# A change to a kernel

A Trainium2 kernel in raw Bass. Each change is traced through the code before it is run; then its result is given, and at the end why.

## The inputs

From the reference program:

~~~python
D_MODEL = 1024
BATCH = 1
SEQ = 256
DEPTH = 2
D_CONV_A = 512
CONV_A_WIDTH = 3
D_CONV_B = 512
CONV_B_WIDTH = 31
N_HEADS = 16
HEAD_DIM = 64
D_ATTN = N_HEADS * HEAD_DIM
BLOCK_Q = 128
N_GROUPS = 4
EXPERTS_PER_GROUP = 8
N_EXPERTS = N_GROUPS * EXPERTS_PER_GROUP
TOP_K = 2
D_EXPERT = 512
ROW_CHUNK = 256
LN_EPS = 1e-5
DEEPNORM_ALPHA = (2 * DEPTH) ** 0.25
DEEPNORM_BETA = (8 * DEPTH) ** -0.25
N_EVEN = (DEPTH + 1) // 2
N_ODD = DEPTH // 2
D_IN_EVEN = 3 * D_CONV_A + 2 * D_CONV_B
D_MIX_EVEN = D_CONV_A + D_CONV_B
RMS_EPS = 1e-6
ROPE_THETA = 500000.0
SSD_HEAD_DIM = 64
SSD_D_INNER = D_MODEL
SSD_HEADS = SSD_D_INNER // SSD_HEAD_DIM
SSD_GROUPS = 4
SSD_D_STATE = 128
SSD_CONV = 4
SSD_CHUNK = 256
SSD_CONV_DIM = SSD_D_INNER + 2 * SSD_GROUPS * SSD_D_STATE
DIL_PAIRS = ((128, 1), (512, 4), (2048, 16))
DIL_HEAD_DIM = 64
DIL_HEADS_PER_GROUP = 8
DIL_HEADS = DIL_HEADS_PER_GROUP * len(DIL_PAIRS)
DIL_QKV = DIL_HEADS * DIL_HEAD_DIM
MOBA_HEAD_DIM = 64
def setup_inputs(seed=0):
    out = dict(first_inputs(seed))
    for name, value in second_inputs(seed + 1).items():
        if name != "x":
            out[name + "_2"] = value
    return out
def setup_inputs(seed=0):
    import zlib
    import numpy as np
    out = dict(_drawn_inputs(seed))
    spreads = {}
    factors = {'even_conv_b_bias': 3.97,
     'even_norm_b_b': 7.411,
     'router_group_b': 8.0,
     'router_expert_b': 6.291,
     'even_conv_b_2': 6.188,
     'even_q_norm_2': 8.0,
     'even_k_norm_2': 8.0,
     'odd_norm_w_2': 5.751,
     'odd_q_norm_2': 8.0,
     'odd_k_norm_2': 8.0}
    for name, (base, spread) in spreads.items():
        noise = np.random.default_rng([zlib.crc32(name.encode()), seed]).standard_normal(out[name].shape)
        drawn = base * np.exp(spread * noise) if base else spread * noise
        out[name] = jnp.asarray(drawn.astype(out[name].dtype))
    for name, factor in factors.items():
        out[name] = (out[name] * factor).astype(out[name].dtype)
    return out
~~~

## The kernel

This version passes the check below. Parts that the changes do not touch are left out, as marked.

~~~python
from contextlib import ExitStack
import numpy as np
import concourse.bass as bass
from concourse import mybir
F32 = mybir.dt.float32
I32 = mybir.dt.int32
ALU = mybir.AluOpType
ACT = mybir.ActivationFunctionType
AX = mybir.AxisListType.X
P = 128
TOK = 256
D = 1024
# ... lines 13 to 79 left out
def constants(c):
# ... lines 81 to 93 left out
    put("iota", np.broadcast_to(SEAT + np.arange(SLOTS), (P, SLOTS)))
    put("rev8", np.broadcast_to(8 - np.arange(8), (P, 8)))
    put("rev4", np.broadcast_to(4 - np.arange(4), (P, 4)))
# ... lines 97 to 125 left out
def build(nc, a, out, first=0, last=5):
# ... lines 127 to 155 left out
    with ctx:
# ... lines 157 to 159 left out
        def sem(name):
            if name not in sems:
                sems[name] = ctx.enter_context(nc.semaphore(name))
            return sems[name]
# ... lines 164 to 166 left out
        spare_w = sb("spare", SLOT_WORDS)
# ... lines 168 to 243 left out
        class Steps:
            def __init__(self, eng, name):
                self.eng, self.sem, self.n = eng, sem(name), 0
            def add(self, ins):
                ins.then_inc(self.sem, 1)
                self.n += 1
            def settle(self):
                if self.n:
                    self.eng.wait_ge(self.sem, self.n)
            def settle_but(self, n):
                self.eng.wait_ge(self.sem, self.n - n)
            def run(self, ins):
                self.add(ins)
                self.settle()
# ... lines 258 to 261 left out
        assert r.at <= SCRATCH
        r = Region(SCRATCH)
        cv_gpad = r(4 * (TOK + CONV_B - 1), "p (m t) -> p m t", m=4)
        cv_sig = r(4 * TOK)
        cv_apad = r(4 * (TOK + CONV_A - 1), "p (m t) -> p m t", m=4)
        r = Region(SCRATCH + 2 * SLOT_WORDS)
        cv_a = r(4 * TOK, "p (m t) -> p m t", m=4)
        cv_y = r(4 * TOK, "p (m t) -> p m t", m=4)
        cv_g = r(4 * TOK, "p (m t) -> p m t", m=4)
        r = Region()
        pick = r(2 * P, "p (t e s) -> p t e s", t=2, e=QUAD)
        xg = r(KT * P, "p (k s) -> p k s", k=KT)
        sg = r(2 * P, "p (b c) -> p b c", b=2)
        hid = r(2 * P, "p (b c) -> p b c", b=2)
        eights = [hid.rearrange("p b c -> p (b c)")[:, 64 * n:64 * n + 64]
                  .rearrange("p (t g j) -> p t g j", t=2, g=4) for n in range(4)]
        hidT = r(QUAD * P, "p (e c) -> p e c", e=QUAD)
        yg = r(D)
        assert r.at == SCRATCH
        others = {SPARE: spare_w[:, :], TABLED: con[:, EARLY:EARLY + SLOT_WORDS]}
        extra_words = [others[j] if j in others else r(SLOT_WORDS) for j in EXTRA]
        extra = [w.rearrange("p (k n) -> p k n", k=4) for w in extra_words]
        pick_w = root_w[:, 0:2 * P].rearrange("p (t e s) -> p t e s", t=2, e=QUAD)
        back = root_w[:, 2 * P:2 * P + TOK]
        r = Region()
        sk_mixT = r(KT * TOK, "p (k t) -> p k t", k=KT)
        sk_a = [r(2 * HEAD_COLS, "p (h c) -> p h c", h=2)]
        r = Region(SCRATCH)
        sk_qk = r(2 * KT * TOK, "p (k t) -> p k t", k=2 * KT)
        sk_v = r(2 * D, "p (t c) -> p t c", t=2)
        sk_z = r(4 * HEAD_COLS, "p (b h c) -> p b h c", b=2, h=2)
        r = Region(SCRATCH + 2 * SLOT_WORDS)
        sk_l, sk_sp = (r(4 * HEAD_COLS, "p (b h c) -> p b h c", b=2, h=2) for _ in range(2))
        sk_a.append(r(2 * HEAD_COLS, "p (h c) -> p h c", h=2))
        xa = arena[:, 0:16 * TOK].rearrange("p (m t) -> p m t", m=16)
        mixT12 = arena[:, 0:12 * TOK].rearrange("p (k t) -> p k t", k=12)
        r = Region(4096)
        ss_z = r(8 * TOK, "p (m t) -> p m t", m=8)
        ss_pad = r(2 * 4 * (TOK + 3), "p (b m t) -> p b m t", b=2, m=4)
        ss_x = r(2 * D, "p (t c) -> p t c", t=2)
        ss_cb = r(4 * HEAD_COLS, "p (g c) -> p g c", g=4)
        ss_arg = r(2 * HEAD_COLS, "p (b c) -> p b c", b=2)
        ss_m = r(4 * HEAD_COLS, "p (b c) -> p b c", b=4)
        ss_csT = r(TOK)
        ss_sq = r(2 * TOK, "p (b t) -> p b t", b=2)
        ss_rope = r(512)
        ss_s = con[:, TABLE_WORDS:TABLE_WORDS + 256]
# ... lines 309 to 314 stand in the diff
        def rope_words(n):
            words = ss_rope if n == 0 and SSD in on else arena[:, 4096 + D:4096 + D + 512]
            return words.rearrange("p (n t h j) -> p n t h j", n=4, t=2, h=8)
        r = Region(6144)
        at_qk = r(2 * D, "p (t c) -> p t c", t=2)
        r = Region(6144 + 2 * 4 * (TOK + 3))
        at_qkT = r(KT * TOK, "p (k t) -> p k t", k=KT)
        at_o_words = r(4 * D)
        at_oT = at_o_words[:, 0:3 * D].rearrange("p (g k t) -> p g k t", g=3, k=4)
        at_g4 = at_o_words[:, 3 * D:4 * D].rearrange("p (k t) -> p k t", k=4)
        at_g5 = at_o_words[:, 2 * D:4 * D].rearrange("p (k t) -> p k t", k=8)
        ss_root = [at_o_words[:, (q + 1) * D:(q + 2) * D] for q in range(3)]
        at_p = ln_w[:, 0:2 * HEAD_COLS].rearrange("p (h c) -> p h c", h=2)
        at_sm = ln_w[:, 2 * HEAD_COLS:4 * HEAD_COLS].rearrange("p (h c) -> p h c", h=2)
        at_stat = ln_w[:, 4 * HEAD_COLS:]
        at_h = at_qk
        at_wx = [arena[:, 4096 + n * D:4096 + (n + 1) * D].rearrange("p (t c) -> p t c", t=2)
                 for n in range(2)]
        junk = at_qkT.rearrange("p k t -> p (k t)").rearrange("p (t c) -> p t c", t=2)
        if sevens:
            free = [slots[(seq[late] + LATE_RING + n) % RING] for n in range(3)]
            w_sum = [free[n // 4][:, (n % 4) * D:(n % 4 + 1) * D]
                     .rearrange("p (k n) -> p k n", k=4) for n in range(W_SUMS)]
            x_sum = [free[2][:, 2 * D + n * 512:2 * D + (n + 1) * 512]
                     .rearrange("p (k t) -> p k t", k=4) for n in range(4)]
        kept_at = CONST["from_on"][0]
        kept = [con[:, kept_at + n * TOK:kept_at + (n + 1) * TOK] for n in range(3)]
        def seven_bank(g):
            if SSD in on and g < base[SSD] + 9:
                return 6
            return {0: 4, 1: 6, 2: 4}.get(g - base[MOBA], 0) if MOBA in on else 0
        def x_sums_set(g):
            if SSD not in on:
                return 0
            return 2 if g >= base[SSD] + 19 else int(g >= base[SSD] + 9)
        def x_sums_no(g):
            return (0, 7, 17)[x_sums_set(g)]
        def added_no(g):
            return seven_no[g] + 5 + 4 * x_sums_set(g)
        def proj_no(g):
            for n, (stage, c) in enumerate(((SSD, 6), (SSD, 9), (SSD, 12), (MOBA, 0), (MOBA, 4))):
                if stage in on and 0 <= g - base[stage] - c < 3:
                    return taken(g_no(n)) + g - base[stage] - c + 1
        def seven_out(g):
            n = proj_no(g)
            grp = max(q for q in range(5 if SSD in on else 2) if taken(q) < n)
            kind = n - taken(grp) - 1
# ... lines 362 to 370 left out
        at_nmx = stat(96, 16, t=2)
# ... lines 372 to 379 left out
        def g_no(n):
            return n if SSD in on else n - 3
# ... lines 382 to 386 left out
        def gain_of(grp, w):
            return C("gain4" if grp < g_no(3) else "gain5")[:, w:w + 1]
        def qk_turn(n):
            return f"qk{n if SSD in on else n + 3}"
# ... lines 391 to 474 left out
                                    sp.dma_start(slots[j % RING], expert_chunk(layer, i, j))\
                                        .then_inc(sem(f"m{layer}_more_in"), 16)
                    sp.wait_ge(sem(f"m{layer}_more_over"), 1)
            def small_loads():
                late = LATE_CONV if first == CONV else slice(EARLY, TABLE_WORDS)
                for words in (slice(P, EARLY), late):
                    sp.dma_start(con[:, words], a["tables"][:, words]).then_inc(const_in, 16)
            def late_tables(words):
                sp.dma_start(con[:, words], a["tables"][:, words]).then_inc(sem("late_in"), 16)
            if first != CONV:
                small_loads()
            for stage in on:
                if stage in (MOE0, MOE1):
                    experts(stage, stage // 2)
                else:
                    for n, src in enumerate(streamed(stage)):
                        if stage == CONV and n == 0:
                            for (k0, k1), name in zip(PIECES, ("w_in0", "piece_in", "late_in")):
                                words = slice(512 * k0, 512 * k1)
                                sp.dma_start(slots[0][:, words], src[:, words])\
                                    .then_inc(sem(name), 16)
                            continue
                        if stage == CONV and n == 2:
                            small_loads()
                        if stage == STICK and n == 2 and first < STICK:
                            late_tables(LATE_STICK)
                        elif stage == SSD and n == 2 and first < SSD:
                            late_tables(LATE_SSD)
                        load(base[stage] + n, src)
            sp.wait_ge(x_ready[0], len(on))
            sp.dma_start(out_v[:, 0, :], x[:, 0, :]).then_inc(sem("out_stored"), 16)
            if MOBA in on:
                sp.wait_ge(sem("x_half"), 2 * sum(n < SSD for n in on) + 1)
            else:
                sp.wait_ge(x_ready[1], len(on))
            sp.dma_start(out_v[:, 1, 0:512], x[:, 1, 0:512]).then_inc(sem("out_stored"), 16)
            sp.wait_ge(x_ready[1], len(on))
            sp.dma_start(out_v[:, 1, 512:], x[:, 1, 512:]).then_inc(sem("out_stored"), 16)
            sp.wait_ge(sem("out_stored"), 48)
        @block.gpsimd
        def _(pool):
            step = Steps(pool, "pool_step")
            def rotate(grp, gains):
                mul = ALU.mult
                for w in range(2):
                    pool.wait_ge(sem("head_y"), 2 * grp + w + 1)
                    v, y, u = head_v[:, w], head_y[:, w], head_w[:, w]
# ... lines 522 to 537 stand in the diff
                    x1, x2 = qk[:, :, :, 0:8], qk[:, :, :, 8:16]
                    order = "_by_parity" if by_parity(grp) else ""
                    cos, sin = (C(n + order).rearrange("p (t j) -> p t j", t=2).unsqueeze(2)
                                .broadcast_to([P, 2, 8, 8]) for n in ("cos", "sin"))
                    part = rope_words(grp)
                    for n, (a_, f) in enumerate(((x1, cos), (x2, sin), (x2, cos), (x1, sin))):
                        step.add(pool.tensor_tensor(part[:, n], a_, f, mul))
                    step.settle()
                    step.add(pool.tensor_tensor(x1, part[:, 0], part[:, 1], ALU.subtract))
                    step.add(pool.tensor_tensor(x2, part[:, 2], part[:, 3], ALU.add))
                    step.settle()
                    pool.sem_inc(sem("at_qk"), 1)
            def sums_by_parity():
                low, high = slice(0, 4), slice(4, 8)
                even, odd = xT_parity[:, :, 0, :], xT_parity[:, :, 1, :]
                pool.wait_ge(sem("product"), 6 * 2 + 5)
                pool.wait_ge(sem("added"), 7)
                for n, (a_, b_, op) in enumerate(((odd[:, low], odd[:, high], ALU.add),
                                                  (x_sum[0], even[:, low], ALU.subtract),
                                                  (even[:, high], x_sum[1], ALU.subtract),
                                                  (even[:, low], odd[:, low], ALU.subtract))):
                    if n in (1, 2):
                        pool.wait_ge(sem("added"), 7 + n)
                    pool.tensor_tensor(x_sum[n], a_, b_, op).then_inc(sem("added"), 1)
            pool.wait_ge(const_in, 32)
            for n, stage in enumerate(on):
                if stage in (CONV, STICK):
                    if n:
                        for t in range(2):
                            pool.wait_ge(x_ready[t], n)
                    for k, v in enumerate((a["ln_mix_g"], a["ln_mix_b"])):
                        pool.dma_start(lnr[:, k, :], v[stage // 2:stage // 2 + 1, :]
                                       .broadcast_to([P, D])).then_inc(ln_in, 16)
                gains = C("qk4") if stage == SSD else C("qk5")
                if stage == SSD:
                    if first < SSD:
                        pool.wait_ge(sem("late_in"), 16 * ((first == CONV) + (first < STICK) + 1))
                    rotate(0, gains)
                    sums_by_parity()
                    rotate(1, gains)
                    rotate(2, gains)
                if stage == MOBA:
                    rotate(g_no(3), gains)
                    rotate(g_no(4), gains)
        @block.tensor
        def _(pe):
            def transposes(name, src, ready=lambda t, kk: None, tiles=(0, 1), at=range(4)):
# ... lines 585 to 692 left out
            def norm_rows(layer, which):
                for j in range(4):
                    r = 8 * layer + 4 * which + j
                    ins = pe.matmul(ps[:, 4 + 2 * which + j // 2, (j % 2) * TOK:(j % 2 + 1) * TOK],
                                    ident[0:16, r:r + 1].broadcast_to([16, P]),
# ... lines 698 to 1158 left out
            def attention(grp, ahead, extra=None, opening=False, fills=None, turned=None):
# ... lines 1160 to 1182 left out
                def fill():
                    if fills:
                        fills.pop(0)()
                    elif parts:
                        some(shares.pop(0))
                    elif begun:
                        half(*begun.pop(), 0, range(2, KT))
                    elif units:
                        half(*units.pop(0), 0)
                    elif extra:
                        extra.pop(0)()
# ... lines 1194 to 1203 left out
                        k = at_qkT[p0:p0 + 64, 4 + h // 2, :]
                        pe.matmul(ps[:, b, 0:P], q[:, 0:P], k[:, 0:P], start=True, stop=True)
                        if by_parity(grp):
                            ins = pe.matmul(ps[:, b, P:TOK], q[:, P:TOK], k[:, P:TOK],
                                            start=True, stop=True)
                            continue
                        ins = pe.matmul(ps[:, b, P:HEAD_COLS], q[:, P:TOK], k, start=True,
                                        stop=True)
                    ins.then_inc(sem("at_scored"), 1)
                def turn_p(pr):
                    n = 4 * grp + pr
                    pe.wait_ge(sem("at_p"), 4 * (n + 1))
                    if n:
                        pe.wait_ge(sem("at_pT_moved"), 2 * n)
                    for hh in range(2):
                        for c in range(2 if by_parity(grp) else 3):
                            ins = pe.transpose(ps[:, 4 + hh, c * P:(c + 1) * P],
                                               at_p[:, hh, c * P:(c + 1) * P], ident)
                    ins.then_inc(sem("at_turned"), 1)
                def mix(pr):
                    n = 4 * grp + pr
                    pe.wait_ge(sem("at_pT_moved"), 2 * (n + 1))
                    if grp and pr % 2 == 0:
                        pe.wait_ge(sem("at_o_moved"), 2 * grp - 1 + pr // 2)
                    b, c = 6 + pr // 2, (pr % 2) * TOK
                    for first_tile in (True, False):
                        for hh in range(2):
                            h, w = 2 * pr + hh, at_pT[:, hh, :]
                            o = ps[64 * hh:64 * hh + 64, b, c:c + TOK]
                            if by_parity(grp):
                                t = 0 if first_tile else 1
                                ins = pe.matmul(o[:, t * P:(t + 1) * P],
                                                at_v[:, t, h * 64:(h + 1) * 64],
                                                w[:, t * P:(t + 1) * P], start=True, stop=True)
                            elif first_tile:
                                pe.matmul(o, at_v[:, 0, h * 64:(h + 1) * 64], w[:, 0:TOK],
                                          start=True, stop=False, skip_group_check=True)
                            else:
                                ins = pe.matmul(o[:, P:], at_v[:, 1, h * 64:(h + 1) * 64],
                                                w[:, TOK:HEAD_COLS], start=False, stop=True,
                                                skip_group_check=True)
                    ins.then_inc(sem("at_mixed"), 1)
                for pr in range(4):
                    scores(pr)
                    fill()
                    if pr:
                        mix(pr - 1)
                    elif opening:
                        pe.wait_ge(sem("at_proj"), taken_up)
                    turn_p(pr)
                if by_parity(grp) and grp == BY_PARITY[-1]:
                    stats_back()
                fill()
                mix(3)
                fill()
            def ssd_dilated():
                g = base[SSD]
                def ready(t, kk):
                    pe.wait_ge(sem(f"h_ready{t}"), kk + 1)
                if MOE1 in on:
                    keep_warm(5)
                transposes("h4", at_h, ready, (0,))
                transposes("h4", at_h, ready, (1,))
                wait_T("h4")
                channels(g, 4)
                channels(g + 1, 6)
                dw = C("dt_w").rearrange("p (k n) -> p k n", k=KT)
                if first < SSD:
                    pe.wait_ge(sem("late_in"), 16 * ((first == CONV) + (first < STICK) + 1))
                for t in range(2):
                    for k in range(KT):
                        ins = pe.matmul(ps[:, 0, t * 16:(t + 1) * 16], xT[:, k, t * P:(t + 1) * P],
                                        dw[:, k, :], start=(k == 0), stop=(k == KT - 1))
                ins.then_inc(sem("ss_dt"), 1)
                for c in (2, 3):
                    pe.wait_ge(sem("ss_taken"), 8 * (c - 1))
                    channels(g + c, 4 + 2 * (c % 2))
                pe.wait_ge(sem("ss_a"), 2)
                av = dt_v[5]
                pe.matmul(ps[:, 1, 0:16], C("upto"), av[:, 0, :], start=True, stop=True)
                pe.matmul(ps[:, 1, 16:32], ones, av[:, 0, :], start=True, stop=False)
                pe.matmul(ps[:, 1, 16:32], C("upto"), av[:, 1, :], start=False, stop=True)
                for t, sums in enumerate((C("upto"), ones)):
                    for p0 in (0, 64):
                        pe.matmul(ps[p0:p0 + 16, 1, 64 + t * P:64 + (t + 1) * P], av[:, 0, :],
                                  sums, start=(t == 0), stop=(t == 0), skip_group_check=True)
                for p0 in (0, 64):
                    ins = pe.matmul(ps[p0:p0 + 16, 1, 64 + P:64 + TOK], av[:, 1, :], C("upto"),
                                    start=False, stop=True, skip_group_check=True)
                ins.then_inc(sem("ss_cs"), 1)
                def turn_x(u):
                    pe.wait_ge(sem("ss_silu"), 4 * (u % 2 + 1))
                    if u >= 2:
                        pe.wait_ge(sem("ss_x"), u - 1)
                    for j in range(4):
                        ins = pe.transpose(bank(2 + u % 2)[:, j * P:(j + 1) * P],
                                           xa[:, 4 * (u % 2) + j, (u // 2) * P:(u // 2 + 1) * P],
                                           ident)
                    ins.then_inc(sem("ss_turned"), 1)
                pe.wait_ge(sem("ss_taken"), 8 * 3)
                channels(g + 4, 4)
                turn_x(0)
# ... lines 1306 to 1321 left out
                def run_sum(h):
# ... lines 1323 to 1327 left out
                    pe.matmul(ps[:, 4 + h % 2, 0:TOK],
                              ident[p0:p0 + 16, p0 + h:p0 + h + 1].broadcast_to([16, P]),
# ... lines 1330 to 1383 left out
                pe.wait_ge(sem("at_pT_moved"), 24)
# ... lines 1385 to 1392 left out
            def block_attention():
# ... lines 1394 to 1407 left out
                attention(g_no(3), [(kind, g + 4 + n) for n, kind in enumerate("qkv")],
# ... lines 1409 to 1417 left out
                def early():
                    arrive(pe, g + 8)
                    pe.wait_ge(sem("at_masked"), 4 * (g_no(4) + 1))
                    pe.wait_ge(sem("at_mixT"), no + 1)
                    output_tile(g + 8, 2, mixT12, 0, 1)
                attention(g_no(4), [], turned=first_weights,
# ... lines 1424 to 1428 left out
                pe.wait_ge(sem("at_pT_moved"), 8 * (g_no(4) + 1))
# ... lines 1430 to 1442 left out
        def _(act):
# ... lines 1444 to 1449 left out
            def move_T(name, dst, scale=1.0, banks=None, order=range(4), moved=moved_T,
                       at=range(4)):
                for b in banks or (0, 1):
                    act.wait_ge(transposed, 4 * turn[name] + order.index(b) + 1)
                    kk = b % 2
                    act.activation(dst[:, 4 * kk:4 * kk + 4, (b // 2) * P:(b // 2 + 1) * P],
                                   bank(at[b]).rearrange("p (k c) -> p k c", k=4), ACT.Copy,
                                   scale=scale).then_inc(moved, 1)
            def done(g):
                act.wait_ge(chunk_done, g + 1)
            def root(n, at=0):
# ... lines 1461 to 1463 left out
                step.run(act.activation(y, root_w[:, at:at + n], ACT.Ln, scale=-2.0))
                act.activation(y, y, ACT.Exp, scale=-0.5).then_inc(sem("norm_act"), 1)
            def two_banks(b):
                return ps[:, b:b + 2, :]
            def conv_mixers():
# ... lines 1469 to 1479 left out
                for m in (2, 3):
                    act.activation(cv_g[:, m, :], cv_gpad[:, m, 0:TOK], ACT.Identity,
                                   bias=C("conv_bb")[:, m:m + 1], scale=taps[:, m, 0:1])\
# ... lines 1483 to 1488 left out
                for m in range(4):
                    act.activation(cv_y[:, m, :], cv_apad[:, m, 0:TOK], ACT.Copy,
                                   scale=taps[:, m, 0:1]).then_inc(sem("cv_act_out"), 1)
# ... lines 1492 to 1495 left out
                for m in range(4):
                    act.activation(cv_mixT[:, 4 + m, :], cv_g[:, m, :], ACT.Silu,
                                   bias=C("norm_b")[:, m:m + 1], scale=C("norm_g")[:, m:m + 1])\
# ... lines 1499 to 1569 left out
            def stick_breaking():
                g = base[STICK]
                if turned_raw:
                    for t in range(2):
                        roots[0] += 1
                        act.wait_ge(sem("norm_dve"), roots[0])
                        act.activation(x[:, t, 512:], bank(2 * t + 1), ACT.Identity,
                                       bias=shift[:, t, 0:1], scale=rstd[:, t, 0:1])\
                            .then_inc(sem("norm_act"), 1)
                    cols = C("ffn_cols")
                    for b in (0, 2):
                        act.wait_ge(transposed, 4 * turn["x2"] + b + 1)
                        for k in range(4):
                            ins = act.activation(
                                xT[:, k, (b // 2) * P:(b // 2 + 1) * P],
                                bank(b)[:, k * P:(k + 1) * P], ACT.Identity,
                                bias=cols[:, KT + k:KT + k + 1], scale=cols[:, k:k + 1])
# ... lines 1587 to 1589 left out
                def take(c):
# ... lines 1591 to 1596 left out
                    else:
                        m = KT * kind + 4 * half
                        ins = act.activation(
                            sk_qk[:, m:m + 4].rearrange("p (b m) t -> p b (m t)", b=2),
                            two_banks(b), ACT.Copy, scale=1.0 if kind else 0.125)
                    ins.then_inc(sem("sk_taken"), 1)
                def log_part(pr):
                    act.wait_ge(sem("sk_az"), pr + 1)
                    step.run(act.activation(sk_l[:, pr % 2], sk_l[:, pr % 2], ACT.Exp,
                                            scale=-1.0))
# ... lines 1607 to 1624 left out
                    act.wait_ge(sem("sk_o"), n + 1)
                    c = (n % 2) * TOK
                    act.activation(sk_mixT[:, n, :], ps[:, 3, c:c + TOK], ACT.Copy)\
                        .then_inc(sem("sk_oT"), 1)
                root(1, 0)
                if MOE1 not in on:
                    root(1, 1)
            def take(kind, g, b=0):
                act.wait_ge(chunk_done, g + 1)
                act.activation(gate_T(kind).rearrange("p (b m) t -> p b (m t)", b=2),
                               two_banks(b), ACT.Silu).then_inc(sem("at_proj"), 1)
            def keep(g, n):
                c, b = seven_no[g], seven_bank(g)
                act.wait_ge(sem("product"), 6 * c + n + 1)
                if n == 0 and proj_no(g) > 1:
                    act.wait_ge(sem("at_proj"), proj_no(g) - 1)
                act.activation(kept[n], ps[:, b + (n == 1), 0:TOK], ACT.Copy)\
                    .then_inc(sem("kept"), 1)
            def squared(grp, kind):
                w = 512 * (kind == "k")
                act.wait_ge(sem("at_proj"), taken(grp) + (kind == "k") + 1)
                if grp or kind == "k":
                    act.wait_ge(sem("head_v"), 2 * grp + (kind == "k"))
                act.activation(sq_words(grp).rearrange("p (t c) -> p t c", t=2),
                               at_qk[:, :, w:w + 512], ACT.Square).then_inc(sem("at_sq"), 1)
            def gate_T(kind):
                return {"gate4": at_g4, "gate5": at_g5[:, 0:4], "gate6": at_g5[:, 4:8]}[kind]
            def head_root(grp, kind):
                w = int(kind == "k")
                act.wait_ge(sem("head_v"), 2 * grp + w + 1)
                step.run(act.activation(head_y[:, w], head_v[:, w], ACT.Ln))
                act.activation(head_y[:, w], head_y[:, w], ACT.Exp, scale=-0.5)\
                    .then_inc(sem("head_y"), 1)
            def attention(grp, out_g, ahead, between=lambda pr: None, late=False):
                if grp in (0, g_no(3)):
                    move_T(qk_turn(grp), at_qkT, gain_of(grp, 0), (0, 2), at=qk_banks(grp))
                else:
                    move_T(qk_turn(grp), at_qkT, gain_of(grp, 0), (2, 0), (2, 3, 0, 1), at=qk_banks(grp))
                cols = TOK if by_parity(grp) else HEAD_COLS
                def exps(pr):
                    n = 4 * grp + pr
                    act.wait_ge(sem("at_max"), n + 1)
                    if n:
                        act.wait_ge(sem("at_turned"), n)
                    for hh in range(2):
                        for t in range(2):
                            h = 2 * pr + hh
# ... lines 1672 to 1677 stand in the diff
                    n = 4 * grp + pr
                    act.wait_ge(sem("at_turned"), n + 1)
                    if n:
                        act.wait_ge(sem("at_mixed"), n)
                    act.activation(at_pT[:, 0, 0:cols], ps[:, 4, 0:cols], ACT.Copy)\
                        .then_inc(sem("at_pT_moved"), 1)
                if len(ahead) == 1:
                    exps(0)
                    move_pT(0)
                    exps(1)
                    if not late:
                        take(*ahead[0])
                    move_pT(1)
                    exps(2)
                    move_pT(2)
                    exps(3)
                    if late:
                        take(*ahead[0])
                    move_pT(3)
                    return
                q, k, v = (g for kind, g in ahead)
                keep(q, 0)
                keep(q, 1)
                exps(0)
                keep(q, 2)
                move_pT(0)
                between(0)
                exps(1)
                move_pT(1)
                between(1)
                squared(grp + 1, "q")
                keep(k, 0)
                exps(2)
                keep(k, 1)
                head_root(grp + 1, "q")
                keep(k, 2)
                move_pT(2)
                exps(3)
                squared(grp + 1, "k")
                move_pT(3)
                keep(v, 0)
                head_root(grp + 1, "k")
                keep(v, 1)
                keep(v, 2)
            def spread(grp):
                act.activation(at_wx[grp % 2].rearrange("p t (h d) -> p (t h) d", d=64),
                               at_wt[:, grp].rearrange("p t h -> p (t h)").unsqueeze(2)
                               .broadcast_to([P, 16, 64]), ACT.Copy).then_inc(sem("at_wx"), 1)
# ... lines 1726 to 1731 left out
            def move_scaled(name, column, moved=moved_T):
                act.wait_ge(transposed, 4 * turn[name] + 2)
                for k in range(4):
                    ins = act.activation(xT[:, 4 + k, 0:P], bank(1)[:, k * P:(k + 1) * P], ACT.Copy,
                                         scale=column[:, 4 + k:5 + k])
                ins.then_inc(moved, 1)
            def ssd_dilated():
# ... lines 1739 to 1743 left out
                def soft_dt():
                    act.wait_ge(sem("ss_a"), 1)
                    step.run(act.activation(dt_v[2], dt_v[1], ACT.Exp, scale=-1.0))
                    act.activation(dt_v[3], dt_v[2], ACT.Ln, bias=ones[:, 0:1])\
                        .then_inc(sem("ss_soft"), 1)
                    act.activation(dt_v[4][:, 0, :], C("a_log"), ACT.Exp).then_inc(sem("ss_soft"), 1)
                w, b = C("conv2_w").rearrange("p (m k) -> p m k", k=4), C("conv2_b")
                for c in range(4):
# ... lines 1752 to 1754 left out
                    for m in range(4):
# ... lines 1756 to 1761 left out
                        act.activation(xa[:, k, :], src, ACT.Identity, bias=b[:, k:k + 1],
                                       scale=w[:, k, 3:4]).then_inc(sem("ss_taken"), 1)
# ... lines 1764 to 1783 left out
                for n in range(SSD_HEADS // 2):
# ... lines 1785 to 1795 left out
                    if n in (2, 4):
                        squared(0, "qk"[(n - 2) // 2])
# ... lines 1798 to 1801 left out
                    if n in (3, 5):
                        head_root(0, "qk"[(n - 3) // 2])
                square(SSD_HEADS // 2 - 1)
                def between(pr):
                    if pr == 0:
                        roots[0] += 1
                        act.wait_ge(sem("norm_dve"), roots[0])
                        step.run(act.activation(ss_root[1], ss_root[0], ACT.Ln, scale=-2.0))
                        act.activation(ss_root[1], ss_root[1], ACT.Exp, scale=-0.5)\
# ... lines 1811 to 1822 left out
            def block_attention():
# ... lines 1824 to 1826 left out
                n = g_no(3)
# ... lines 1828 to 1855 left out
        def _(dve):
            step = Steps(dve, "dve_step")
# ... lines 1858 to 1861 left out
            def move_T(name, dst, banks=(2, 3), column=None, order=range(4), at=range(4),
                       gain=None):
                for b in banks:
# ... lines 1865 to 1872 left out
                    else:
                        f = column[:, 4 * kk:4 * kk + 4].unsqueeze(2).broadcast_to([P, 4, P])
# ... lines 1875 to 1882 left out
            def root_begin(o, i, scale, eps, at=0):
                v, y, w = root_parts(o, at)
                dve.tensor_scalar(v, i, -0.5 * scale, -0.5 * eps, mul, add)\
# ... lines 1886 to 1898 left out
            def inv_root(o, i, scale, eps):
                root_end(o, root_begin(o, i, scale, eps))
# ... lines 1901 to 1907 left out
            def layer_norm(stage, before_last=lambda: None):
# ... lines 1909 to 1918 left out
                def statistics(t):
                    for n in range(2) if mixer else (1,):
                        half_statistics(at, t, n)
                    step.settle()
# ... lines 1923 to 1985 left out
            def conv_mixers():
# ... lines 1987 to 2001 left out
                step.settle()
# ... lines 2003 to 2014 left out
                step.settle()
# ... lines 2016 to 2018 left out
                step.settle()
# ... lines 2020 to 2027 left out
                step.run(dve.tensor_tensor(
                    cv_g, cv_g, ps[:, 6:7, 0:TOK].broadcast_to([P, 4, TOK]), sub))
# ... lines 2030 to 2032 left out
                dve.tensor_tensor(cv_g, cv_g, cv_rstd.unsqueeze(1).broadcast_to([P, 4, TOK]), mul)\
# ... lines 2034 to 2039 left out
            places = C("iota").unsqueeze(1).unsqueeze(1).broadcast_to(dims)
            def pick_four(four):
                rk = rankm[:, :, four].unsqueeze(3).broadcast_to(dims)
                return dve.tensor_tensor(pick, places, rk, eq)
            def moe_round(tag, rnd, chunk, first_chunk, weigh=None):
# ... lines 2045 to 2062 left out
                def quad(i, closing=False):
                    dve.wait_ge(s("gathered"), i * 2 + (g0 + 2))
                    four = slice(i * QUAD, i * QUAD + QUAD) if closing else bass.ds(i * QUAD, QUAD)
                    wt = wt32[:, :, four].unsqueeze(3).broadcast_to(dims)
# ... lines 2067 to 2084 left out
                    if closing:
                        dve.wait_ge(s("scattered"), SCATTERS * (rnd + 1) - 2)
                        half_statistics((0, 2), 1, 0)
                        step.settle()
# ... lines 2089 to 2092 left out
            def experts(stage, layer):
# ... lines 2094 to 2099 left out
                four, rv4 = [P, 2, 4, 8], C("rev4").unsqueeze(1).broadcast_to([P, 2, 4])
                rv8 = C("rev8").unsqueeze(1).unsqueeze(1).broadcast_to(four)
                el = lg[:, :, 4:36].rearrange("p t (g j) -> p t g j", g=4)
                tie, one, lower, second = eights
                of_group = g1h.unsqueeze(3).broadcast_to(four)
                def eight(v):
                    return v.unsqueeze(3).broadcast_to(four)
# ... lines 2107 to 2109 left out
                dve.tensor_tensor(ge_m, lg[:, :, 0:4], gm.broadcast_to([P, 2, 4]), sub)\
                    .then_inc(sem("exp_arg"), 1)
                step.settle()
# ... lines 2113 to 2122 left out
                step.add(dve.tensor_tensor(g1h, rv4, gidx.unsqueeze(2).broadcast_to([P, 2, 4]),
# ... lines 2124 to 2158 left out
                def weigh():
                    for which, v in ((0, one), (1, second)):
                        step.add(dve.tensor_tensor(
                            v, v, w12[:, which].unsqueeze(3).broadcast_to(four), mul))
                    step.settle()
# ... lines 2164 to 2190 left out
            def stick_breaking():
# ... lines 2192 to 2213 left out
                later_mask = C("stick_add").unsqueeze(1).broadcast_to([P, 2, HEAD_COLS])
# ... lines 2215 to 2331 left out
                if not added:
                    corner_add(g)
                if kind == 2 and grp:
                    dve.wait_ge(sem("at_mixed"), 4 * grp)
                dve.wait_ge(sem("added"), added_no(g))
                dve.wait_ge(sem("kept"), 3 * c + 3)
                dve.tensor_tensor(o22, kept[1], kept[2], add)
            def front(g):
                c, b = seven_no[g], seven_bank(g)
                dve.wait_ge(sem("product"), 6 * c + 6)
                dve.tensor_tensor(seven_out(g)[0], kept[0], ps[:, b, TOK:], add)
            def crossed(g):
                c, b = seven_no[g], seven_bank(g)
                dve.wait_ge(chunk_done, g + 1)
                dve.wait_ge(sem("kept"), 3 * c + 3)
                dve.tensor_tensor(seven_out(g)[2], kept[2].unsqueeze(1).broadcast_to([P, 2, TOK]),
                                  bank(b + 1).rearrange("p (n c) -> p n c", n=2), add)\
                    .then_inc(sem("at_proj"), 1)
            def attention(grp, out_g, mask, g_ahead=None, between=lambda pr: None,
                          last=lambda: None, turned=lambda: None, opened=lambda: None,
                          scored=lambda: None):
                if grp in (0, g_no(3)):
                    opened()
                    move_T(qk_turn(grp), at_qkT, (1, 3), at=qk_banks(grp), gain=gain_of(grp, 1))
                else:
                    move_T(qk_turn(grp), at_qkT, (3, 1), order=(2, 3, 0, 1), at=qk_banks(grp),
                           gain=gain_of(grp, 1))
                cols = TOK if by_parity(grp) else HEAD_COLS
                def masked(pr, begun=lambda: None):
                    n = 4 * grp + pr
                    dve.wait_ge(sem("at_scored"), n + 1)
                    if n:
                        dve.wait_ge(sem("at_p"), 4 * n)
                    dve.tensor_tensor(at_sm[:, :, 0:cols], ps[:, 2:4, 0:cols],
                                      mask[:, 0:cols].unsqueeze(1).broadcast_to([P, 2, cols]),
                                      add)\
                        .then_inc(sem("at_masked"), 1)
                    begun()
                    dve.wait_ge(sem("at_masked"), n + 1)
                    hs = slice(2 * pr, 2 * pr + 2)
                    mx = at_mx[:, out_g]
                    if by_parity(grp):
                        step.add(dve.tensor_reduce(
                            mx[:, :, hs].rearrange("p t h -> p h t"),
                            at_sm[:, :, 0:TOK].rearrange("p h (t c) -> p h t c", t=2), AX,
                            ALU.max))
                    else:
# ... lines 2379 to 2386 stand in the diff
                    if n:
                        dve.wait_ge(sem("at_mixed"), n)
                    dve.tensor_copy(at_pT[:, 1, 0:cols], ps[:, 5, 0:cols])\
                        .then_inc(sem("at_pT_moved"), 1)
                def move_o(b):
                    dve.wait_ge(sem("at_mixed"), 4 * grp + 2 * b + 2)
                    o, i = at_oT[:, out_g, 2 * b:2 * b + 2, :], bank(6 + b)
                    if by_parity(grp):
                        o = o.rearrange("p k (a r) -> p k r a", r=PARITIES)
                        i = i.rearrange("p (k r a) -> p k r a", k=2, r=PARITIES)
                    else:
                        i = i.rearrange("p (k t) -> p k t", k=2)
                    dve.tensor_copy(o, i)\
                        .then_inc(sem("at_o_moved"), 1)
                if g_ahead is None:
                    turned()
                    masked(0)
                    move_pT(0)
                    masked(1)
                    move_pT(1)
                    between(1)
                    masked(2)
                    scored()
                    move_pT(2)
                    between(2)
                    masked(3)
                    move_o(0)
                    move_pT(3)
                    between(3)
                    last()
                    move_o(1)
                    return
                q, k, v = range(g_ahead, g_ahead + 3)
                n, room = 4 * seven_no[q], 4 * seven_no[q] + 12
                if grp == 1 and SSD in on:
                    ahead_to = room
                else:
                    ahead_to = 4 * len(sevens)
                sums = iter((8, 10, 13, 14, 15, 16))
                if SSD in on and grp < 2:
                    sums = iter(((7, 9, 12, 13, 13, 14), (6, 9, 11, 12, 12, 12))[grp])
                def w_ahead():
                    w_sums(min(n + next(sums), ahead_to))
                to_parities = grp == 0 and SSD in on
                masked(0)
                w_ahead()
                move_pT(0)
# ... lines 2434 to 2465 left out
            def ssd_dilated():
# ... lines 2467 to 2478 left out
                d = dt_v
                def steps():
                    dve.wait_ge(sem("ss_dt"), 1)
                    step.run(dve.tensor_tensor(
                        d[0], ps[:, 0, 0:32].rearrange("p (t h) -> p t h", t=2),
                        C("dt_b").unsqueeze(1).broadcast_to([P, 2, 16]), add))
# ... lines 2485 to 2488 left out
                    dve.scalar_tensor_tensor(d[5], d[6], -1.0,
                                             d[4][:, 0:1, :].broadcast_to([P, 2, 16]), mul, mul)\
# ... lines 2491 to 2513 left out
                for u in range(4):
                    if u == 2:
                        w_sums(4)
                    t, hs = u // 2, slice(8 * (u % 2), 8 * (u % 2) + 8)
                    dve.wait_ge(sem("ss_turned"), u + 1)
                    dve.tensor_tensor(
# ... lines 2520 to 2522 left out
                        d[6][:, t, hs].unsqueeze(2).broadcast_to(hd), mul).then_inc(sem("ss_x"), 1)
# ... lines 2524 to 2549 left out
                for n in range(SSD_HEADS // 2 + 1):
# ... lines 2551 to 2564 left out
                    if n in (3, 5):
                        mean_squares(0, "qk"[(n - 3) // 2])
# ... lines 2567 to 2581 left out
                def between(pr):
# ... lines 2583 to 2588 left out
                    elif pr:
# ... lines 2590 to 2594 left out
                        if pr == 4:
                            step.settle()
# ... lines 2597 to 2611 left out
                dve.tensor_tensor(em3, mx3, lm.unsqueeze(1).broadcast_to([P, 3, 16]), sub)\
# ... lines 2613 to 2617 left out
                dve.tensor_tensor(wt3, em3, ls.unsqueeze(1).broadcast_to([P, 3, 16]), mul)\
# ... lines 2619 to 2654 left out
            def block_attention():
# ... lines 2656 to 2663 left out
                n, no = g_no(3), (1 if two else 0)
# ... lines 2665 to 2738 left out
def tables(a):
# ... lines 2740 to 2745 left out
    def row(v):
        return np.broadcast_to(v.reshape(1, -1), (P, v.size))
# ... lines 2748 to 2766 left out
    for n, name in ((4, "even"), (5, "odd")):
        gains = [a[f"{name}_{kind}_norm_2"][0] for kind in "qk"]
        put(f"qk{n}", row(np.concatenate([g[0:16] for g in gains])))
# ... lines 2770 to 2789 left out
~~~

## The check

Each version is built for the chip and then run in the instruction-level simulator with its race detector on. The run must end, and the outputs must be finite and agree with the reference within bounds. A version can fail by a data race, a semaphore race, a deadlock, NaN or inf, wrong values, a read of memory that it has not written, or a refusal by the build. The simulator fills memory that was never written with NaN and refuses most reads of bytes that still belong to an earlier tile. The race detector takes semaphore waits and drains, with what follows from them, as order. Queue order serves between TensorE's matmuls and transposes, except in the row-tile case below; on another engine it does not order a compute instruction's write after an earlier compute instruction's read, whatever the distance. It also counts as data races, when nothing orders them, two engines on one PSUM bank and 32-partition quadrant, reads included; two matmuls from different row tiles of one tiling mode into one bank and quadrant; and two Pool instructions in which different Q7 cores both read or both write the same 16 partitions, the cores being counted from each operand's start partition. A wait on an engine's compute instruction covers its earlier compute instructions. Most reads of SBUF or PSUM bytes last written under another tensor's name are refused, padding included.

## Change 1, to the kernel above

~~~diff
--- before.py
+++ after.py
@@ -309,6 +309,8 @@
         dt_v = [ss_s[:, 32 * n:32 * n + 32].rearrange("p (t h) -> p t h", t=2) for n in range(8)]
         at_v = arena[:, 2048:3072].rearrange("p (t c) -> p t c", t=2)
         at_pT = arena[:, 3072:3072 + 2 * HEAD_COLS].rearrange("p (h c) -> p h c", h=2)
+        def query_root(grp):
+            return dt_v[grp % 2][:, :, 0:8]
         def sq_words(n):
             at = 3072 if n == 0 and SSD in on else 4096
             return arena[:, at:at + D]
@@ -522,16 +524,16 @@
                     step.run(pool.tensor_tensor(u, v, y, mul))
                     step.run(pool.tensor_tensor(u, u, y, mul))
                     step.run(pool.tensor_scalar(u, u, -0.5, 1.5, mul, ALU.add))
-                    step.run(pool.tensor_tensor(u, u, y, mul))
-                    heads = [P, 2, 8, 64]
+                    step.run(pool.tensor_tensor(query_root(grp) if w == 0 else u, u, y, mul))
                     qk = at_qk[:, :, 512 * w:512 * w + 512].rearrange("p t (h d) -> p t h d", d=64)
                     gain = gains[:, 16 * w:16 * w + 16].unsqueeze(1).unsqueeze(1)
                     pool.wait_ge(sem("at_proj"), taken(grp) + w + 1)
-                    for t in range(2):
-                        step.add(pool.tensor_tensor(
-                            qk[:, t], qk[:, t], u[:, t].unsqueeze(2).broadcast_to([P, 8, 64]),
-                            mul))
-                    step.settle()
+                    if w:
+                        for t in range(2):
+                            step.add(pool.tensor_tensor(
+                                qk[:, t], qk[:, t],
+                                u[:, t].unsqueeze(2).broadcast_to([P, 8, 64]), mul))
+                        step.settle()
                     turning = qk[:, :, :, 0:16]
                     step.run(pool.tensor_tensor(turning, turning,
                                                 gain.broadcast_to([P, 2, 8, 16]), mul))
@@ -1672,6 +1674,7 @@
                             c = slice(0, P) if t == 0 else slice(P, cols)
                             act.activation(at_p[:, hh, c], at_sm[:, hh, c], ACT.Exp,
                                            bias=at_nmx[:, t, h:h + 1],
+                                           scale=query_root(grp)[:, t, h:h + 1],
                                            accum_out=at_den[:, out_g, t, h:h + 1])\
                                 .then_inc(sem("at_p"), 1)
                 def move_pT(pr):
@@ -2379,8 +2382,12 @@
                         step.add(dve.tensor_reduce(mx[:, 0, hs], at_sm[:, :, 0:P], AX, ALU.max))
                         step.add(dve.tensor_reduce(mx[:, 1, hs], at_sm[:, :, P:], AX, ALU.max))
                     step.settle()
-                    dve.tensor_scalar(at_nmx[:, :, hs], mx[:, :, hs], -1.0, None, mul)\
+                    dve.scalar_tensor_tensor(at_nmx[:, :, hs], mx[:, :, hs], -1.0,
+                                             query_root(grp)[:, :, hs], mul, mul)\
                         .then_inc(sem("at_max"), 1)
+                    if pr == 3 and grp < g_no(3):
+                        dve.wait_ge(sem("at_max"), n + 1)
+                        step.run(dve.tensor_tensor(mx, mx, query_root(grp), mul))
                 def move_pT(pr):
                     n = 4 * grp + pr
                     dve.wait_ge(sem("at_turned"), n + 1)
~~~

### Trace

**1. Hunks in order.**
- Hunk 1 adds `query_root(grp)`, the view `dt_v[grp % 2][:, :, 0:8]`. It lies in `ss_s`, 32 words per `dt_v` entry.
- Hunk 2 (Pool, `rotate`) sends the last root product for `w == 0` to `query_root(grp)` instead of `u`. It skips the multiply of the query columns of `at_qk` by the root, and the settle that went with it. `heads` goes.
- Hunk 3 (ScalarE, `exps`) adds the `scale=` operand, a `[P,1]` view of the root.
- Hunk 4 (VectorE, `masked`) makes `at_nmx` equal to `mx * -1 * root`. For `pr == 3 and grp < g_no(3)` it then rewrites `mx` in place, after the `at_max` increment. Semaphores: `at_max`, `dve_step`.

**2. Algebra.** Is the query root separable from the scores? Rope and the gains are linear along the row, and the root is one positive number per token and head, so it commutes with both. The exponent becomes `root*(s+mask) - root*max(s+mask)`, which is the old one provided the mask only has to be very negative. The mask's values are in left-out lines; a positive factor keeps its sign. `rotate` computes the root from `head_v`, which belongs to the same `at_qk` rows whose queries land on the score partitions, so groups in parity order stay consistent. The printed code shows no wrong value.

**3. Operand legality.** `query_root` is `[P,2,8]`, the shape of `mx[:, :, 0:8]`; with `hs` it is `[P,2,2]`. All are fp32 in SBUF. The ScalarE page allows a per-partition pointer for scale as well as for bias. The `scalar_tensor_tensor` takes an immediate and two SBUF tensors starting at partition 0. Pool touches only SBUF. All of these are legal.

**4. Who writes the root before its first read?** For group 0, Pool waits `head_y >= 1`, writes `dt_v[0]` through `step.run`, and later does `pool.sem_inc(sem("at_qk"), 1)` behind `step.settle()`. The query transposes need that turned `at_qk`; `move_T`, the scores, `at_scored`, `masked` and then `at_max` follow. ScalarE's `exps` waits `at_max >= n+1`. Pool to VectorE and ScalarE is therefore ordered through PE.

**5. Does a later root overwrite one still in use?** `rotate(2)` writes `dt_v[0]` again after `head_y >= 5`.
- ScalarE raises that in `head_root(grp + 1, "q")` during group 1, which is after all four `exps` of group 0.
- The same `head_root` waits `head_v >= 5`, group 2's VectorE statistic, taken during group 1, which follows group 0's `mx` product.
- Group 1's root goes to `dt_v[1]` after `head_y >= 3`, and group 3's comes after `head_y >= 7`. Group 4 takes `dt_v[0]` two groups later again.

Alternation by two is enough.

**6. Earlier tenants of `dt_v[0]` and `dt_v[1]`.** `steps()` writes `d[0]` and `soft_dt` reads `dt_v[1]`. ScalarE raises `head_y` 1 only in its SSD loop at `n == 3`, after `soft_dt`. Whether the head loop reads `d[0]` or `d[1]` again is in left-out lines. This stays a risk, not a finding.

**7. The removed multiply.** Query columns 16 to 63 of each head are no longer written by Pool. Pool still waits `at_proj >= taken(grp) + w + 1` before the turning product and signals `at_qk` afterwards, so PE's read is covered for the untouched columns too. The key half keeps its multiply and settle.

**8. `at_nmx` and same-engine hazards.** `step.settle()` precedes the read of `mx`. The in-place product waits `at_max >= n+1`: 4 for group 0, 8 for group 1, 12 for group 2. That orders it after the previous instruction's read of `mx`. `step.run` then settles it. Within VectorE it is sound.

**9. Who else reads `mx`, and after what?** Until now `mx` was final before `at_max` rose, so any engine ordered behind `at_max`, or behind `at_p` which follows it, could read it. Now the final write of a group comes after the `at_max` increment.

On VectorE the readers `mx3` and `em3` follow in program order, after `step.run`.

On PE, `attention` has this after the last `turn_p`:
`if by_parity(grp) and grp == BY_PARITY[-1]: stats_back()`
The name, the place and the mixing of parity-ordered groups with token-ordered ones in `mx3` say that it brings the maxima and denominators back to token order, reading `at_mx` on TensorE. Its body is left out.

**10. Run of the last parity group, taken as group 2, `n = 11` at `pr == 3`.**
- VectorE: write `at_nmx`, `at_max` becomes 12; wait for 12; `mx = mx * root`; `move_o(0)`; `move_pT(3)` waits `at_turned >= 12`.
- ScalarE: `at_max >= 12`, four exps, `at_p` becomes 48.
- PE: `turn_p(3)` waits `at_p >= 48`, transposes, then `stats_back()`, then `fill()` and `mix(3)`, which waits `at_pT_moved >= 24`.

PE's printed waits before `stats_back` reach VectorE only up to the `at_max` increment. The `mx` product lies behind that increment. The first printed wait that covers it is the `at_pT_moved >= 24` in `mix(3)`, after `stats_back`. Even a wait on `at_masked` inside it would name an instruction ahead of the product.

**11. Could timing hide it?** The exps and transposes take longer than the small product, so values might come out right. Between these two engines the race detector counts only semaphore order, however, and nothing printed orders TensorE's read of group 2's `mx` with VectorE's write. A hidden wait in `stats_back` on something VectorE signals after `masked(3)`, such as `at_o_moved`, would close this. The old code needed no such wait for `mx`.

**12. Groups 0, 1, 3 and 4.** Group 1's product is followed by `move_pT(3)`, whose increment PE waits on in `mix(3)` of group 1, so it is ordered long before `stats_back`. Group 0 is alike. Groups 3 and 4 have no product, and their `at_nmx` is ordered by `at_max`.

**13. Weighing.** Counts, shapes and algebra hold, and no new wait can block. The forecast fault is the in-place rescale of `mx` after `at_max`, against PE's `stats_back` in the last parity group: a data race on SBUF. A second possible race is the reuse of `dt_v` during the SSD loop. The bodies of both are hidden, so some chance of a pass remains.

Verdict before the run: it fails with a data race (chance of passing: 35 in 100).

### Result

The version failed with a data race.

~~~text
RaceCondition: Single-core race (core 0)
READ(spare) without proper synchronization with prior op WRITE(spare) which is DVE instruction #782, but this READ is only synchronized with DVE instructions through #781.
Prior Instruction I-8774 : DVE TensorTensor wait:S[at_max]>=12 out=[dt.float32@spare_set+3728:[[4096, 128], [1, 16]]] in=[dt.float32@spare_set+3728:[[4096, 128], [1, 16]], dt.float32@tables_sb_set+4644:[[5500, 128], [16, 2], [1, 8]]] op=AluOpType.mult  update:S[dve_step]++1
Current Instruction I-5126 :  PE Matmult out=[dt.float32@ps_set+1920:[[4096, 128], [1, 32]]] in=[dt.float32@spare_set+3720:[[4096, 128], [48, 2], [16, 2], [1, 8]], dt.float32@tables_sb_set+2556:[[5500, 128], [1, 128]]] start_tensor_calc=True stop_tensor_calc=False tile_size=(128, 128) tile_position=(0, 0) 
~~~

## Trying a fix

Steps 9 and 10 found this. The write, DVE #782, is the `mx` product waiting `at_max>=12`; the PE matmul reading 3720 onward, likely in `stats_back`, is ordered only through #781, the `at_nmx` instruction. One cure is to let the product precede the `at_max` increment.

~~~diff
--- before.py
+++ after.py
@@ -2383,10 +2383,8 @@
                         step.add(dve.tensor_reduce(mx[:, 1, hs], at_sm[:, :, P:], AX, ALU.max))
                     step.settle()
-                    dve.scalar_tensor_tensor(at_nmx[:, :, hs], mx[:, :, hs], -1.0,
-                                             query_root(grp)[:, :, hs], mul, mul)\
+                    step.run(dve.tensor_tensor(mx[:, :, hs], mx[:, :, hs],
+                                               query_root(grp)[:, :, hs], mul))
+                    dve.tensor_scalar(at_nmx[:, :, hs], mx[:, :, hs], -1.0, None, mul)\
                         .then_inc(sem("at_max"), 1)
-                    if pr == 3 and grp < g_no(3):
-                        dve.wait_ge(sem("at_max"), n + 1)
-                        step.run(dve.tensor_tensor(mx, mx, query_root(grp), mul))
                 def move_pT(pr):
                     n = 4 * grp + pr
~~~

Each pair's maximum is now scaled and settled before its `at_nmx` instruction raises `at_max`, so the existing path through `at_p` to PE covers the last write of `mx`. Values stay the same, and PE gets no new wait that could block. `dve_step` gains counts, which `Steps` tracks itself. Groups 3 and 4 now scale `mx` too, as the passing kernel's maxima were. A later race on the reused `dt_v` words remains possible. Chance of passing: 84 in 100.

The patched version passed the check.

The pass confirms that scaling and settling `mx` before `at_max` closes the race; the patched version was not run on a chip. It cures the fault without a new wait on PE. Given up are the fused `scalar_tensor_tensor` and the scaling after the increment: every pair of all five groups now settles one more product before `at_max`. Placing `stats_back()` after `mix(3)`, whose wait for `at_pT_moved` covers the product, is another candidate, untested; the product need not precede the increment if PE waits for something that covers it.

## Why change 1 failed

The deciding rule is the checker's, as the check states it: the race detector takes semaphore waits and drains, with what follows from them, as order, and a wait on an engine's compute instruction covers its earlier compute instructions, not a later one. In the passing kernel `mx` was final before `at_max`, so PE's wait on `at_p` protected the read. On a chip nothing else holds PE back, and the architecture page of the Trainium skill calls unsynchronised access to the same memory a real hazard, so unscaled maxima could be read; not run.

The trace in hindsight. The forecast was right. Step 10 decided it, and its counts of 12, 48 and 24 hold when recounted. Step 9 names `em3` as a reader of the maxima, but the printed line writes `em3` from `mx3`; this does not touch the finding. Step 9 also inferred, from the name and the place, that `stats_back` reads the maxima on TensorE; the message shows a PE read of those words, and that it belongs to `stats_back` stays likely, since the body is not printed. Step 11's doubt about a hidden wait is settled. Step 6 left the reuse of `dt_v` open because of left-out lines; the patched version keeps that reuse and is not reported. Step 2's mask values also rested on left-out lines; the pass settles them for this check.

To carry over. When a change adds a write to a buffer after the semaphore increment that used to mark it final, list every reader on other engines and check that each waits, directly or through other waits, for the new write itself, for a later compute instruction of the writing engine or for a signal behind a drain of that engine, or move the write ahead of the increment.
